# Two token mixers, then a product-key expert layer with final normalisation

A Trainium2 kernel in raw Bass, and a series of changes to it. Each change is traced through the code, then its result is given.

Five engine streams run in one block and are ordered only by counting semaphores. SP and Pool load weights, the tensor engine multiplies, and the scalar and vector engines evacuate, split and normalise. The expert phase makes 32 steps (4 token tiles of 128 by 8 heads) of 16 experts each. For each expert, Pool gathers rows into one of 8 `ring` slots, the vector engine forms a dot product in place, the scalar engine applies Gelu, the vector engine builds a scaled diagonal in `diag`, and the tensor engine accumulates that diagonal times the expert's second half into two PSUM banks. Between dots the vector engine selects the next steps' keys and indices in small pieces separated by drains, while `slot_free` returns ring slots to Pool.

## The inputs

The reference program's inputs, by name, type and shape:

~~~text
x: float32 [1, 512, 1024]
ln_g: float32 [1, 1024]
ln_b: float32 [1, 1024]
pool_w_in: float32 [1, 1024, 4096]
pool_w_grp: float32 [1, 4, 512, 512]
pool_scale: float32 [1, 2048]
pool_w_out: float32 [1, 2048, 1024]
nsa_w_in: float32 [0, 1024, 3632]
nsa_cmp_pos_k: float32 [0, 32, 64]
nsa_cmp_w1_k: float32 [0, 2048, 256]
nsa_cmp_w2_k: float32 [0, 256, 64]
nsa_cmp_pos_v: float32 [0, 32, 64]
nsa_cmp_w1_v: float32 [0, 2048, 256]
nsa_cmp_w2_v: float32 [0, 256, 64]
nsa_w_out: float32 [0, 1024, 1024]
c_2: float32 [1, 1024]
w_ada_2: float32 [1, 1024, 6144]
b_ada_2: float32 [1, 6144]
norm1_g_2: float32 [1, 1024]
w_in_2: float32 [1, 1024, 2560]
conv_a_w_2: float32 [1, 3, 512]
conv_b_w_2: float32 [1, 4, 512]
conv_b_b_2: float32 [1, 512]
w_r_2: float32 [1, 8, 64, 64]
b_r_2: float32 [1, 8, 64]
w_i_2: float32 [1, 8, 64, 64]
b_i_2: float32 [1, 8, 64]
lru_lambda_2: float32 [1, 8, 64]
gn_a_2: float32 [1, 512]
gn_b_2: float32 [1, 512]
w_out_2: float32 [1, 1024, 1024]
norm2_g_2: float32 [1, 1024]
w_q_2: float32 [1, 1024, 1024]
sub_keys_2: float32 [1, 8, 2, 128, 64]
expert_u_2: float32 [1, 16384, 1024]
expert_v_2: float32 [1, 16384, 1024]
final_g_2: float32 [1024]
~~~

## The kernel

This version passes the check below. Parts that the changes do not touch are left out, as marked.

~~~python
import concourse.bass as bass
from concourse import mybir
from contextlib import ExitStack
P = 128
T = 512
NT = T // P
DM = 1024
KD = DM // P
WINDOWS = (2, 4, 8, 16)
NG = len(WINDOWS)
GC = 4
PAD = 16
NKP = NG * GC
ADA_W = 512
ADA_K = KD // 2
PAIRS = (2, 3, 3, 2)
PAIR0 = (0, 2, 5, 8, 10)
NPAIR = 12
ADA_RING = 2
ADA_ACC = 3
WSLOTS = 4
NIN = NG * 8
NWO = 16
NRES = 6
NSEQ = NIN + NWO - NRES
FIRST2 = NIN + NWO
NJ = 4
XR, GR, GCT, XA, GB = range(5)
HEADS = 8
TOPK = 16
NKEYS = 128
DKH = 64
RING = 8
EARLY = 3
STEPS = NT * HEADS
SLOTS = HEADS * TOPK
LN_EPS = 1e-5
EPS = 1e-6
ALPHA = 2.0 ** 0.25
LOWEST = -3.0e38
C_C, C_SCALE = 0, 8
C_CONVA, C_CONVB = 24, 36
C_CBB, C_BR, C_BI, C_LAM, C_GNA, C_GNB, NPAR = 52, 56, 60, 64, 68, 72, 76
def mixers_and_peer(nc, x, xT, par, ln_g, ln_b, w_in, w_grp, w_out, w_ada, b_ada, norm1, w_in2,
                    w_r, w_i, w_out2, norm2, w_q, keysT, experts, final_g, out):
    f32, u32, f32r = mybir.dt.float32, mybir.dt.uint32, mybir.dt.float32r
    ALU, ACT, AX = mybir.AluOpType, mybir.ActivationFunctionType, mybir.AxisListType
    with ExitStack() as ctx:
        def sb(name, shape, dt=f32):
            return ctx.enter_context(nc.sbuf_tensor(name, shape, dt))
        def sem(name):
            return ctx.enter_context(nc.semaphore(name))
        XRES = (nc.sbuf_base + 31) // 32 * 32
        xres = sb("xres", [P, NT, DM])
        ada = sb("ada", [P, 6, DM])
        LNW = (nc.sbuf_base + 31) // 32 * 32
        lnw = sb("lnw", [P, 2, DM])
        ident = sb("ident", [P, P])
        ones = sb("ones", [P, P])
        headmean = sb("headmean", [P, P])
# ... lines 61 to 67 left out
        KB = 256
        ARENA = (nc.sbuf_base + 31) // 32 * 32
        arena = sb("arena", [P, 156 * KB])
        def view(kb, n):
            at = int(kb * KB)
            return arena[:, at:at + n]
        def parts(name, kb, slots, n):
            t = nc.alloc_sbuf_tensor_at(name, [P, slots, 2, n], f32r, offset=ARENA + int(kb * 1024))
            return t
# ... lines 77 to 127 left out
        def hl_of(n):
            if NSEQ <= n < FIRST2:
                i = n - NSEQ
                return wres_hl[:, i, :, :] if i < 4 else wres2_hl[:, i - 4, :, :]
            r = n % WSLOTS
            if r < WSLOTS - 1:
                return w_hl[:, r, :, :]
            return w_hl_lnw[:, :, :] if n < NSEQ else w_hl_top[:, :, :]
        def raw_of(n):
            if NSEQ <= n < FIRST2:
                i = n - NSEQ
                return view((76 + 8 * i if i < 4 else 60 + 8 * (i - 4)) + 4, DM)
            r = n % WSLOTS
            if r < WSLOTS - 1:
                return view(32 + 8 * r + 4, DM)
            return lnw[:, 1, :] if n < NSEQ else view(152, DM)
        def raw_arrival(n):
            if n < NSEQ:
                return raw_arr[n % WSLOTS], 16 * (n // WSLOTS + 1)
            if n < FIRST2:
                return res_arr[n - NSEQ], 16
            return raw2_arr[n % WSLOTS], 16 * ((n - FIRST2) // WSLOTS + 1)
        def mm_count(n):
            return n + 1 if n < NSEQ else n + 1 - NRES
        def ada_bank(p):
            if p >= PAIR0[NG]:
                return ps[6 + p - PAIR0[NG]]
            g = max(g for g in range(NG) if PAIR0[g] <= p)
            return ps[4 + p - PAIR0[g]]
# ... lines 157 to 165 left out
        esum = sb("esum", [P, 1])
        idx = sb("idx", [P, 2, TOPK], u32)
        ps = [ctx.enter_context(nc.psum_tensor(f"ps{i}", [P, T], f32)) for i in range(8)]
        par_in, bada_in, x_in, ln_in = map(sem, ("par_in", "bada_in", "x_in", "ln_in"))
# ... lines 170 to 198 left out
        gates_mm = sem("gates_mm")
        norm_mm = sem("norm_mm")
        xr_copied, gg_ready, gc_copied, sig_ready, sq_ready = map(
            sem, ("xr_copied", "gg_ready", "gc_copied", "sig_ready", "sq_ready"))
        cx_ready, yb_ready, ya_ready, yT_ready = map(sem, ("cx_ready", "yb_ready", "ya_ready", "yT_ready"))
        v_ready = sem("v_ready")
        tanh_ready = sem("tanh_ready")
        om_ready, om_root = sem("om_ready"), sem("om_root")
        var_ready, row_ready, root_ready = sem("var_ready"), sem("row_ready"), sem("root_ready")
        rn_ready = sem("rn_ready")
        h2n_ready = sem("h2n_ready")
        y2_mm, y2_read, h2_ready, h2_tr, h2T_ready = map(
            sem, ("y2_mm", "y2_read", "h2_ready", "h2_tr", "h2T_ready"))
        q_mm, q_copied, score_mm, score_ready = map(sem, ("q_mm", "q_copied", "score_mm", "score_ready"))
        arr = [sem(f"arr{r}") for r in range(RING)]
        slot_free = sem("slot_free")
        pool_go = sem("pool_go")
        vec_go = sem("vec_go")
        best_ready, exp_ready, idx_ready = map(sem, ("best_ready", "exp_ready", "idx_ready"))
        dots_done, gelu_done, diag_ready = map(sem, ("dots_done", "gelu_done", "diag_ready"))
        tile_mm, tile_read = sem("tile_mm"), sem("tile_read")
        out_ready, out_stored, outb_free = sem("out_ready"), sem("out_stored"), sem("outb_free")
        def score_out(h, c):
            return ps[6 + c][:, h % 2 * NKEYS:(h % 2 + 1) * NKEYS]
        block = ctx.enter_context(nc.Block())
        def row_on_all(row):
            return row.rearrange("(a n) -> a n", a=1).to_broadcast([P, DM])
        @block.sync
        def _(sp):
            def load_chunk(n):
                if n < NSEQ:
# ... lines 230 to 235 left out
                elif n < FIRST2:
                    src = w_out[n - NIN, :, :]
                else:
                    src = w_in2[(n - FIRST2) // 5, (n - FIRST2) % 5, :, :]
                sp.dma_start(raw_of(n), src).then_inc(raw_arrival(n)[0], 16)
# ... lines 241 to 268 left out
            for e in range(2):
                r = slice(64 * e, 64 * e + 64)
                sp.dma_start(bdr[r, :, r], w_r[e, :, :, :]).then_inc(bd_in, 16)
                sp.dma_start(bdi[r, :, r], w_i[e, :, :, :]).then_inc(bd_in, 16)
            sp.dma_start(keys.rearrange("p h n -> p (h n)"), keysT).then_inc(keys_in, 16)
            for n in range(FIRST2 + WSLOTS, FIRST2 + 5 * NJ):
                load_chunk(n)
                if n == FIRST2 + 6:
                    sp.wait_ge(h1_tr, NT)
                    sp.dma_start(wout2.rearrange("p k f -> p (k f)"), w_out2).then_inc(wout2_in, 16)
            sp.wait_ge(w_mm, mm_count(FIRST2 + 5 * NJ - 1))
            sp.dma_start(wq.rearrange("p k f -> p (k f)"), w_q).then_inc(wq_in, 16)
            sp.wait_ge(h2_ready, NT)
            sp.dma_start(fing, row_on_all(final_g)).then_inc(fing_in, 16)
            with sp.Fori(0, NT, 1) as t:
                for half in range(2):
                    sp.wait_ge(out_ready, 2 * t + half + 1)
                    c = slice(half * T, (half + 1) * T)
                    sp.dma_start(out[bass.ds(t * P, P), c], outb[:, c]).then_inc(out_stored, 16)
                sp.wait_ge(out_stored, 32 * t + 32)
                sp.sem_inc(outb_free, 1)
        @block.gpsimd
        def _(pool):
            nc.gpsimd.memset(ident[:, :], 0.0).then_inc(consts, 1)
            nc.gpsimd.memset(ones[:, :], 1.0).then_inc(consts, 1)
            nc.gpsimd.iota(iota16[:, :], pattern=[[1, TOPK]], base=0, channel_multiplier=0,
                           allow_small_or_imprecise_dtypes=True).then_inc(consts, 1)
            nc.gpsimd.iota(invcnt[:, :], pattern=[[1, PAD]], base=1, channel_multiplier=0,
                           allow_small_or_imprecise_dtypes=True).then_inc(consts, 1)
            pool.wait_ge(consts, 4)
            nc.gpsimd.affine_select(out=ident[:, :], in_=ident[:, :], compare_op=ALU.not_equal, fill=1.0,
                                    base=0, pattern=[[-1, P]], channel_multiplier=1).then_inc(consts, 1)
            def load_ada(b):
                if b >= ADA_RING:
                    pool.wait_ge(ada_acc, b - ADA_RING + 1)
                pool.dma_start(adaring[:, b % ADA_RING, :, :].rearrange("p k f -> p (k f)"),
                               w_ada[b, :, :]).then_inc(ada_arr[b % ADA_RING], 16)
            def load_grp(g):
                if g:
                    pool.wait_ge(grp_mm, GC * g)
                pool.dma_start(wgrp.rearrange("p c d -> p (c d)"), w_grp[g, :, :]).then_inc(grp_arr, 16)
            pool.wait_ge(x_hi, KD)
            load_ada(0)
            load_ada(1)
            load_grp(0)
            for n in range(6):
                pool.dma_start(ada[:, n, :], row_on_all(b_ada[n * DM:(n + 1) * DM])).then_inc(bada_in, 16)
            pool.dma_start(ntmp, row_on_all(norm1)).then_inc(ntmp_in, 16)
            for b in range(ADA_RING, 2 * NPAIR):
                load_ada(b)
                for g in range(1, NG):
                    if b == 2 * PAIR0[g] + 1:
                        load_grp(g)
                if b == 2 * PAIR0[2] + 3:
                    pool.wait_ge(ada_added, 4)
                    pool.dma_start(ntmp, row_on_all(norm2)).then_inc(ntmp_in, 16)
            pool.wait_ge(yout_mm, NT)
            nc.gpsimd.memset(bdr, 0.0).then_inc(bd_zero, 1)
            nc.gpsimd.memset(bdi, 0.0).then_inc(bd_zero, 1)
            pool.wait_ge(w_mm, mm_count(FIRST2 + 5 * NJ - 1))
            with pool.Fori(0, STEPS // 2, 1) as i:
                for e in range(2):
                    pool.wait_ge(idx_ready, 2 * i + e + 1)
                    pool.sem_inc(pool_go, 1)
                    for n in range(TOPK):
                        pool.wait_ge(slot_free, 2 * TOPK * i + TOPK * e + n + 1)
                        pool.sem_inc(pool_go, 1)
                        nc.gpsimd.indirect_dma_start(
                            ring[:, n % RING, :], None, experts,
                            bass.IndirectOffsetOnAxis(ap=idx[:, e, n:n + 1], axis=0)).then_inc(arr[n % RING], 16)
        @block.tensor
        def _(pe):
            mm = nc.tensor.matmul
            def split_mm(dst, lhs, rhs, first, final):
                mm(dst, lhsT=lhs[0], rhs=rhs[0], start=first, stop=False)
                mm(dst, lhsT=lhs[0], rhs=rhs[1], start=False, stop=False)
                return mm(dst, lhsT=lhs[1], rhs=rhs[0], start=False, stop=final)
            def chunk_mm(dst, w, x_hl, tok=slice(0, T), x_ready=None):
                for k in range(KD):
                    if x_ready is not None:
                        pe.wait_ge(x_ready, k + 1)
                    c = slice(k * P, (k + 1) * P)
                    last = split_mm(dst[:, tok], (w[:, 0, c], w[:, 1, c]), (x_hl[:, k, 0, tok], x_hl[:, k, 1, tok]),
                                    k == 0, k == KD - 1)
                if tok.stop == T:
                    last.then_inc(w_mm, 1)
            pe.wait_ge(consts, 5)
            pe.wait_ge(vconsts, 1)
            def sum_ada(p):
                pe.wait_ge(ada_acc, 2 * p + 2)
                mm(ada_bank(p)[:, :], lhsT=ones[:, :], rhs=adaacc[:, p % ADA_ACC, :], start=True,
                   stop=True).then_inc(acc_mm, 1)
            for g in range(NG):
                for s in range(2 * GC):
                    pe.wait_ge(lo_ready, 8 * g + s + 1)
                    if g and s < GC:
                        pe.wait_ge(yin_ready, GC * (g - 1) + s + 1)
                    if g and s >= GC:
                        pe.wait_ge(z_ready, GC * (g - 1) + s - GC + 1)
                        if s - GC < PAIRS[g - 1]:
                            pe.wait_ge(ada_added, PAIR0[g - 1] + s - GC + 1)
                    chunk_mm(ps[s], hl_of(8 * g + s), xT_hl, x_ready=x_lo if g == 0 and s == 0 else None)
                for d in range(GC):
                    for c in range(GC):
# ... lines 373 to 381 left out
            def wout_mm(c, t, first, final):
                bank = ps[4 * (c // 8) + t]
                w = hl_of(NIN + c)
                for i in range(2):
                    k, f = 2 * (c % 8) + i, slice(i * T, (i + 1) * T)
                    tok = slice(t * P, (t + 1) * P)
                    last = split_mm(bank[:, :], (yin_hi[:, k, tok], yin_lo[:, k, tok]), (w[:, 0, f], w[:, 1, f]),
                                    first and i == 0, final and i == 1)
                return last
            for c in range(NWO - NRES):
# ... lines 392 to 410 left out
            def transpose_h1(t):
                pe.wait_ge(h1_ready, t + 1)
                for k in range(KD):
                    bank = ps[t] if k < 4 else ps[4 + t]
                    last = nc.tensor.transpose(bank[:, (k % 4) * P:(k % 4 + 1) * P],
                                               h1tmp[:, t % 2, k * P:(k + 1) * P], ident[:, :])
                last.then_inc(h1_tr, 1)
# ... lines 418 to 425 left out
            def head_means(n):
                pe.wait_ge(sq_ready, n + 1)
                if n:
                    pe.wait_ge(rn_ready, n)
                mm(ps[7][:, :], lhsT=headmean[:, :], rhs=(sqb if n % 2 == 0 else sqa)[:, 0:T],
                   start=True, stop=True).then_inc(norm_mm, 1)
            pe.wait_ge(h1_lo, 2 * NT)
            read_by = {XR: xr_copied, GR: gg_ready, GCT: gc_copied, XA: v_ready, GB: ya_ready}
            for j in range(NJ):
                for s in range(5):
# ... lines 436 to 444 left out
                    if s == GR:
                        pe.wait_ge(bd_in, 64)
                        pe.wait_ge(cx_ready, j + 1)
                        if j:
                            pe.wait_ge(sig_ready, 2 * j)
                        mm(ps[5][:, :], lhsT=bdr[:, j, :], rhs=cx[:, 0:T], start=True, stop=True).then_inc(gates_mm, 1)
                        mm(ps[6][:, :], lhsT=bdi[:, j, :], rhs=cx[:, 0:T], start=True, stop=True).then_inc(gates_mm, 1)
            def wout2_mm(t, half, early):
                for n, k in enumerate(k for k in range(KD) if (k % NJ < NJ - 1) == early):
                    last = mm(ps[2 * t + half][:, :], lhsT=yT[:, k, t * P:(t + 1) * P],
                              rhs=wout2[:, k, half * T:(half + 1) * T], start=early and n == 0,
                              stop=not early and n == 1)
                if not early:
                    last.then_inc(y2_mm, 1)
            pe.wait_ge(yT_ready, 2 * NJ - 2)
            pe.wait_ge(wout2_in, 16)
            wout2_mm(0, 0, True)
            head_means(2 * NJ - 2)
            head_means(2 * NJ - 1)
            pe.wait_ge(gc_copied, NJ)
            pe.wait_ge(v_ready, NJ)
            wout2_mm(0, 1, True)
            wout2_mm(1, 0, True)
            pe.wait_ge(yT_ready, 2 * NJ)
            wout2_mm(0, 0, False)
            wout2_mm(0, 1, False)
            wout2_mm(1, 1, True)
            wout2_mm(1, 0, False)
            wout2_mm(1, 1, False)
            def transpose_h2(src, bank):
                for k in range(KD):
                    last = nc.tensor.transpose(ps[bank + k // 4][:, (k % 4) * P:(k % 4 + 1) * P],
                                               src[:, k * P:(k + 1) * P], ident[:, :])
                last.then_inc(h2_tr, 1)
            def query(h, bank):
                for k in range(KD):
                    last = mm(ps[bank][:, 0:P], lhsT=wq[:, k, (h % HEADS) * P:(h % HEADS + 1) * P],
                              rhs=h2T[:, k, :], start=(k == 0), stop=(k == KD - 1))
                last.then_inc(q_mm, 1)
            def score(h, bank):
                for c in range(2):
                    r = slice(DKH * c, DKH * c + DKH)
                    last = mm(ps[bank + c][:, 0:NKEYS], lhsT=qT[r, h % 2, :], rhs=keys[r, h % HEADS, :],
                              start=True, stop=True)
                last.then_inc(score_mm, 1)
            pe.wait_ge(h2_ready, 1)
            transpose_h2(h2[:, 0, :], 0)
            pe.wait_ge(wq_in, 16)
            pe.wait_ge(keys_in, 16)
            pe.wait_ge(h2T_ready, 2)
            query(0, 0)
            query(1, 1)
            pe.wait_ge(q_copied, 1)
            score(0, 6)
            pe.sem_inc(slot_free, EARLY)
            wout2_mm(2, 0, True)
            pe.wait_ge(q_copied, 2)
            pe.wait_ge(y2_read, 2)
            score(1, 2)
            wout2_mm(2, 0, False)
            wout2_mm(2, 1, True)
            wout2_mm(2, 1, False)
            pe.wait_ge(score_ready, 2)
            for half in range(2):
                for early in (True, False):
                    wout2_mm(3, half, early)
            pe.wait_ge(y2_mm, 2 * NT)
            pe.sem_inc(slot_free, RING - EARLY)
            pe.wait_ge(y2_read, NT)
            pe.sem_inc(tile_read, 2)
            pe.wait_ge(vconsts, 2)
            with pe.Fori(0, NT, 1) as t:
                pe.wait_ge(tile_read, 2 * t + 2)
                for e in range(HEADS):
                    h = e + 2
                    for n in range(TOPK):
                        pe.wait_ge(diag_ready, t * (HEADS * TOPK) + TOPK * e + n + 1)
                        for half in range(2):
                            last = mm(ps[half][:, :], lhsT=diag[:, n % RING, :],
                                      rhs=ring[:, n % RING, DM + half * T:DM + (half + 1) * T],
                                      start=(e == 0 and n == 0), stop=(e == HEADS - 1 and n == TOPK - 1))
                            if e == HEADS - 1 and n == TOPK - 1 and half == 0:
                                last.then_inc(tile_mm, 1)
                        last.then_inc(slot_free, 1)
                        if n == 1:
                            if h == HEADS:
                                pe.wait_ge(h2T_ready, 2 * t + 4)
                            query(h, 2 + h % 2)
                        if n == 4:
                            pe.wait_ge(q_copied, HEADS * t + h + 1)
                            pe.wait_ge(score_ready, 2 * HEADS * t + 2 * (h - 1))
                            for c in range(2):
                                r = slice(DKH * c, DKH * c + DKH)
                                last = mm(score_out(h, c), lhsT=qT[r, h % 2, :], rhs=keys[r, h % HEADS, :],
                                          start=True, stop=True)
                            last.then_inc(score_mm, 1)
                        if n == 5 and h == HEADS - 1:
                            pe.wait_ge(h2n_ready, t + 1)
                            transpose_h2(h2next, 2)
        @block.scalar
        def _(act):
            def hi_part(n):
                act.wait_ge(*raw_arrival(n))
                nc.scalar.copy(hl_of(n)[:, 0, :], raw_of(n)).then_inc(hi_ready, 1)
# ... lines 549 to 556 left out
            def grp_hi_parts(g, *chunks):
                for c in chunks:
                    act.wait_ge(grp_arr, 16 * g + 16)
                    if g:
                        act.wait_ge(grp_mm, GC * g)
                    nc.scalar.copy(wgrp_hi[:, c, :], wgrp[:, c, :]).then_inc(grp_hi, 1)
                    act.wait_ge(m_ready, GC * g + c + 1)
                    nc.scalar.copy(pooled_hi[:, c, :], pooled[:, c, :]).then_inc(grp_hi, 1)
            for g in range(NG):
                for s in range(GC):
# ... lines 567 to 570 left out
                    nc.scalar.copy(upad[:, s, PAD:], ps[s][:, :]).then_inc(u_ready, 1)
                    if g == 0 and s == 1:
                        act.wait_ge(lam_one, 1)
                        nc.scalar.activation(lscr[:, 0, :], lscr[:, 0, :], ACT.Exp, scale=-1.0).then_inc(lam_exp, 1)
# ... lines 575 to 587 left out
            def yin_hi_part(c):
                act.wait_ge(yin_ready, c + 1)
                nc.scalar.copy(yin_hi[:, c, :], yin[:, c, :]).then_inc(yin_hi_ready, 1)
# ... lines 591 to 597 left out
            def root_of_squares(row, junk, nth):
                act.wait_ge(row_ready, nth)
                nc.scalar.activation(junk, row, ACT.Square, accum_out=stats[:, 14:15])
                act.drain()
                nc.scalar.activation(stats[:, 14:15], stats[:, 14:15], ACT.Sqrt, scale=1.0 / DM,
                                     bias=stats[:, 15:16]).then_inc(root_ready, 1)
            def h1_hi_part(t):
                act.wait_ge(h1_tr, t + 1)
                for b in range(2):
                    k, tok = slice(4 * b, 4 * b + 4), slice(t * P, (t + 1) * P)
                    nc.scalar.copy(h1T_hl[:, k, 0, tok],
                                   ps[4 * b + t][:, :].rearrange("p (k f) -> p k f", k=4)).then_inc(h1_hi, 1)
# ... lines 610 to 621 left out
            def head_root(n):
                act.wait_ge(norm_mm, n + 1)
                if n:
                    act.wait_ge(yT_ready, n)
                nc.scalar.activation(rn[:, 0:T], ps[7][:, :], ACT.Sqrt, bias=stats[:, 15:16]).then_inc(rn_ready, 1)
            def next_hi(i):
                if i + 3 < 5 * NJ:
                    hi_part(FIRST2 + i + 3)
# ... lines 630 to 666 left out
            def copy_h2T(nth, bank):
                act.wait_ge(h2_tr, nth)
                for b in range(2):
                    nc.scalar.copy(h2T[:, 4 * b:4 * b + 4, :],
                                   ps[bank + b][:, :].rearrange("p (k f) -> p k f", k=4)).then_inc(h2T_ready, 1)
            def copy_q(h, bank, nth):
                act.wait_ge(q_mm, nth)
                nc.scalar.copy(qT[:, h % 2, :], ps[bank][:, 0:P]).then_inc(q_copied, 1)
            def copy_score(bank, nth):
                act.wait_ge(score_mm, nth)
                for c in range(2):
                    nc.scalar.copy(cur[:, c, :], ps[bank + c][:, 0:NKEYS]).then_inc(score_ready, 1)
            root_of_squares(xres[:, 0, :], junk2, NT + 1)
            copy_h2T(1, 0)
            root_of_squares(xres[:, 1, :], junk2, NT + 2)
            copy_q(0, 0, 1)
            copy_score(6, 1)
            copy_q(1, 1, 2)
            act.wait_ge(best_ready, 1)
            nc.scalar.activation(best[:, :], best[:, :], ACT.Exp, accum_out=esum[:, :]).then_inc(exp_ready, 1)
            act.wait_ge(idx_ready, 1)
            copy_score(2, 2)
            root_of_squares(xres[:, 2, :], junk2, NT + 3)
            root_of_squares(xres[:, 3, :], junk2, NT + 4)
            act.wait_ge(vconsts, 2)
            def act_step(step, parity, switch=None, row=None):
                for n in range(TOPK):
                    act.wait_ge(dots_done, step * TOPK + n + 1)
                    nc.scalar.activation(acts[:, parity, n:n + 1], dots[:, parity, n:n + 1], ACT.Gelu).then_inc(gelu_done, 1)
                    if n == 3:
                        copy_q(parity, 2 + parity, step + 3)
                        act.wait_ge(best_ready, step + 2)
                        nc.scalar.activation(best[:, :], best[:, :], ACT.Exp, accum_out=esum[:, :]).then_inc(exp_ready, 1)
                    if n == 6:
                        act.wait_ge(score_mm, step + 3)
                        for c in range(2):
                            nc.scalar.copy(cur[:, c, :], score_out(parity, c)).then_inc(score_ready, 1)
                    if n == 2 and row is not None:
                        root_of_squares(outb, junk2, row)
                    if n == 9 and switch is not None:
                        copy_h2T(switch + 2, 2)
            act_step(0, 0)
            act_step(1, 1)
            with act.Fori(0, NT - 1, 1) as t:
                act.wait_ge(h2_tr, t + 1)
                nc.scalar.copy(h2next, h2[:, t + 1, :]).then_inc(h2n_ready, 1)
                for e in range(2, HEADS + 2):
                    act_step(t * HEADS + e, e % 2, t if e == HEADS - 3 else None,
                             t + 2 * NT + 1 if e == HEADS + 1 else None)
            act.wait_ge(h2_tr, NT)
            nc.scalar.copy(h2next, h2[:, NT, :]).then_inc(h2n_ready, 1)
            for e in range(2, HEADS):
                act_step((NT - 1) * HEADS + e, e % 2, NT - 1 if e == HEADS - 3 else None)
            root_of_squares(outb, junk2, 3 * NT)
        @block.vector
        def _(dve):
# ... lines 723 to 732 left out
            dve.drain()
            dve.sem_inc(vconsts, 1)
            def lo_part(n):
                dve.wait_ge(hi_ready, n + 1)
                tt(hl_of(n)[:, 1, :], raw_of(n), hl_of(n)[:, 0, :].bitcast(f32), ALU.subtract).then_inc(lo_ready, 1)
# ... lines 738 to 752 left out
            def lam_tail(part):
                if part == 0:
                    dve.wait_ge(lam_exp, 1)
                    ts(lscr[:, 0, :], lscr[:, 0, :], 1.0, None, ALU.add).then_inc(lam_one, 1)
                if part == 1:
                    dve.wait_ge(lam_ln, 1)
                    tt(lrate[:, :], lscr[:, 0, :], lscr[:, 1, :], ALU.add)
                    dve.drain()
                    ts(lrate[:, :], lrate[:, :], -4.0, None, ALU.mult).then_inc(lrate_ready, 1)
            def ada_half(b):
                p, dst = b // 2, adaacc[:, b // 2 % ADA_ACC, :]
# ... lines 764 to 774 left out
            def ada_add(p):
                dve.wait_ge(acc_mm, p + 1)
                q, c = p // 2, slice(p % 2 * ADA_W, (p % 2 + 1) * ADA_W)
                dst = ada[:, q, c]
                dve.wait_ge(bada_in, 96)
                last = tt(dst, ada_bank(p)[:, :], dst, ALU.add)
                if q in (1, 4):
                    dve.wait_ge(ntmp_in, 16 if q == 1 else 32)
                    dve.drain()
                    last = stt(dst, dst, 1.0, ntmp[:, c], ALU.add, ALU.mult)
                last.then_inc(ada_added, 1)
# ... lines 786 to 803 left out
            def yin_lo_part(c):
                dve.wait_ge(yin_hi_ready, c + 1)
                tt(yin_lo[:, c, :], yin[:, c, :], yin_hi[:, c, :].bitcast(f32), ALU.subtract).then_inc(yin_lo_ready, 1)
            def split_grp(g, c):
                for n, (dst, src, hi) in enumerate(((wgrp_lo, wgrp, wgrp_hi), (pooled_lo, pooled, pooled_hi))):
                    dve.wait_ge(grp_hi, 2 * GC * g + 2 * c + n + 1)
                    last = tt(dst[:, c, :], src[:, c, :], hi[:, c, :].bitcast(f32), ALU.subtract)
                last.then_inc(grp_lo, 1)
            def gated(g, d):
                c = GC * g + d
                dve.wait_ge(grp_mm, c + 1)
                dve.wait_ge(z_ready, c + 1)
                stt(yin[:, c, :], ps[d][:, :], pars[:, C_SCALE + c:C_SCALE + c + 1], zs[:, d, :],
                    ALU.mult, ALU.mult).then_inc(yin_ready, 1)
# ... lines 818 to 862 left out
            def first_half(t):
                row = xres[:, t, 0:T]
                stt(row, row, ALPHA, ps[t][:, :], ALU.mult, ALU.add)
                dve.drain()
                nc.vector.bn_stats(lnst[:, t, 0:6], row)
# ... lines 868 to 875 left out
            def inverse_root(col, nth):
                dve.wait_ge(root_ready, nth)
                nc.vector.reciprocal(stats[:, col:col + 1], stats[:, col:col + 1])
                dve.drain()
            def h1_lo_part(t):
                for b in range(2):
                    dve.wait_ge(h1_hi, 2 * t + b + 1)
                    k, tok = slice(4 * b, 4 * b + 4), slice(t * P, (t + 1) * P)
                    tt(h1T_hl[:, k, 1, tok], ps[4 * b + t][:, :].rearrange("p (k f) -> p k f", k=4),
                       h1T_hl[:, k, 0, tok].bitcast(f32), ALU.subtract).then_inc(h1_lo, 1)
# ... lines 886 to 915 left out
            def par(col, j):
                return pars[:, col + j:col + j + 1]
            def head_norm(n):
                j = n // 2
                y, gn, k = (gg, C_GNB, NJ + j) if n % 2 == 0 else (ya, C_GNA, j)
                dve.wait_ge(rn_ready, n + 1)
                nc.vector.reciprocal(rn[:, 0:T], rn[:, 0:T])
                dve.drain()
                stt(yT[:, k, :], y[:, 0:T], par(gn, j), rn[:, 0:T], ALU.mult, ALU.mult).then_inc(yT_ready, 1)
            def next_lo(i):
                if i < 5 * NJ:
                    lo_part(FIRST2 + i)
            for j in range(NJ):
# ... lines 929 to 955 left out
                dve.drain()
                ts(o, o, 0.0, None, ALU.max).then_inc(om_ready, 1)
                next_lo(5 * j + 5)
                dve.wait_ge(w_mm, NSEQ + 5 * j + XA + 1)
# ... lines 960 to 963 left out
                ca = ya[:, 0:T]
                ts(ca, vp[:, 0:T], pars[:, w:w + 1], None, ALU.mult)
                for k in range(1, 3):
                    dve.drain()
# ... lines 968 to 988 left out
                dve.drain()
                tt(row, row, xtmp, ALU.add).then_inc(row_ready, 1)
                dve.drain()
                tt(hrow, row, ada[:, 4, :], ALU.mult)
                inverse_root(14, 2 * NT + t + 1)
                stt(hrow, hrow, stats[:, 14:15], ada[:, 3, :], ALU.mult, ALU.add).then_inc(h2_ready, 1)
            make_h2(0)
            make_h2(1)
            cf = cand.rearrange("p a b -> p (a b)")
            def key_piece(c, piece):
                dve.drain()
                if piece == 0:
                    nc.vector.max(topv[:, c, 0:8], cur[:, c, :])
                    dve.drain()
                    nc.vector.max_index(topi[:, c, 0:8], topv[:, c, 0:8], cur[:, c, :])
                if piece == 1:
                    nc.vector.match_replace(rest[:, 0:NKEYS], topv[:, c, 0:8], cur[:, c, :], LOWEST)
                    dve.drain()
                    nc.vector.max(topv[:, c, 8:16], rest[:, 0:NKEYS])
                if piece == 2:
                    nc.vector.max_index(topi[:, c, 8:16], topv[:, c, 8:16], rest[:, 0:NKEYS])
                    dve.drain()
                    ts(topf[:, c, :], topi[:, c, :], float(NKEYS) if c == 0 else 1.0, None, ALU.mult)
            def pair_piece(piece):
                dve.drain()
                if piece == 0:
                    tt(cand, topv[:, 0, :].unsqueeze(2).to_broadcast([P, TOPK, TOPK]),
                       topv[:, 1:2, :].to_broadcast([P, TOPK, TOPK]), ALU.add)
                    dve.drain()
                    nc.vector.max(best[:, 0:8], cf)
                if piece == 1:
                    nc.vector.max_index(bpos[:, 0:8], best[:, 0:8], cf)
                if piece == 2:
                    nc.vector.match_replace(rest, best[:, 0:8], cf, LOWEST)
                    dve.drain()
                    nc.vector.max(best[:, 8:16], rest)
                if piece == 3:
                    nc.vector.max_index(bpos[:, 8:16], best[:, 8:16], rest)
                    nc.vector.tensor_copy(top1[:, :], best[:, 0:1])
                if piece == 4:
                    ts(best[:, :], best[:, :], top1[:, 0:1], None, ALU.subtract).then_inc(best_ready, 1)
                    ts(ab[:, :, 0], bpos[:, :], 4, None, ALU.logical_shift_right)
                    ts(ab[:, :, 1], bpos[:, :], TOPK - 1, None, ALU.bitwise_and)
                    dve.drain()
                    nc.vector.tensor_copy(abf[:, :, :], ab[:, :, :])
            def index_piece(piece, to):
                dve.drain()
                if piece == 0:
                    tt(hot, abf[:, :, :].unsqueeze(3).to_broadcast([P, TOPK, 2, TOPK]),
                       iota16[:, :].unsqueeze(1).unsqueeze(1).to_broadcast([P, TOPK, 2, TOPK]), ALU.is_equal)
                if piece == 1:
                    tt(hot, hot, topf[:, :, :].unsqueeze(1).to_broadcast([P, TOPK, 2, TOPK]), ALU.mult)
                if piece == 2:
                    nc.vector.tensor_reduce(idxf, hot.rearrange("p k c a -> p k (c a)"), AX.X, ALU.add)
                if piece == 3:
                    nc.vector.tensor_copy(idx[:, to, :], idxf).then_inc(idx_ready, 1)
            def gate_piece(to):
                nc.vector.reciprocal(esum[:, :], esum[:, :])
                dve.drain()
                ts(gate[:, to, :], best[:, :], esum[:, 0:1], None, ALU.mult)
                dve.drain()
            dve.wait_ge(score_ready, 2)
# ... lines 1051 to 1068 left out
            dve.drain()
            dve.sem_inc(vconsts, 1)
            dve.sem_inc(outb_free, 1)
            nc.vector.tensor_copy(h2cur, h2[:, 0, :])
            dve.drain()
            def output(t, piece):
                c = slice(piece % 2 * T, (piece % 2 + 1) * T)
                if piece < 2:
                    if piece == 0:
                        dve.wait_ge(outb_free, t + 1)
                        dve.sem_inc(vec_go, 1)
                        dve.wait_ge(tile_mm, t + 1)
                    else:
                        dve.wait_ge(slot_free, (t + 1) * SLOTS + RING)
                    tt(outb[:, c], ps[piece][:, :], ada[:, 5, c], ALU.mult).then_inc(tile_read, 1)
                elif piece < 4:
                    dve.drain()
                    last = tt(outb[:, c], outb[:, c], xres[:, t, c], ALU.add)
                    if piece == 3:
                        last.then_inc(row_ready, 1)
                else:
                    if piece == 4:
                        dve.wait_ge(fing_in, 16)
# ... lines 1092 to 1094 left out
            def two_steps(s0, done=None):
                for e in range(2):
                    step = s0 + e
                    for n in range(TOPK):
                        dve.wait_ge(arr[n % RING], step * (16 * TOPK // RING) + 16 * (n // RING + 1))
                        urow = ring[:, n % RING, 0:DM]
                        nc.vector.tensor_tensor_reduce(
                            out=urow, in0=urow, in1=h2cur, scale=1.0, scalar=0.0, op0=ALU.mult,
                            op1=ALU.add, accum_out=dots[:, e, n:n + 1]).then_inc(dots_done, 1)
                        if n < 3:
                            pair_piece(n + 2)
                        elif n < 7:
                            index_piece(n - 3, 1 - e)
                        elif n == 7:
                            dve.wait_ge(exp_ready, step + 2)
                            dve.sem_inc(vec_go, 1)
                            gate_piece(1 - e)
                        else:
                            if n == 8:
                                dve.wait_ge(score_ready, 2 * step + 6)
                                dve.sem_inc(vec_go, 1)
                            if n < 14:
                                key_piece((n - 8) // 3, (n - 8) % 3)
                            else:
                                pair_piece(n - 14)
                        dve.wait_ge(gelu_done, step * TOPK + n + 1)
                        ts(diag[:, n % RING, :], ident[:, :], acts[:, e, n:n + 1], gate[:, e, n:n + 1],
                           ALU.mult, ALU.mult).then_inc(diag_ready, 1)
                        if done is not None:
                            for piece in beside.get((e, n), ()):
                                output(done, piece)
            two_steps(0)
            with dve.Fori(0, NT - 1, 1) as t:
                with dve.Fori(0, HEADS // 2 - 1, 1) as i:
                    two_steps(t * HEADS + i * 2 + 2)
                dve.drain()
                nc.vector.tensor_copy(h2cur, h2[:, t + 1, :])
                dve.drain()
                two_steps(t * HEADS + HEADS, done=t)
            with dve.Fori(0, HEADS // 2 - 1, 1) as i:
                two_steps(i * 2 + (NT - 1) * HEADS + 2)
            for piece in range(6):
                output(NT - 1, piece)
_OUT = (1, T, DM)
def kernel(**inputs):
    import numpy as np
    import concourse.bacc as bacc
    from concourse.bass_utils import run_bass_kernel_spmd
    a = {k: np.asarray(v) for k, v in inputs.items()}
    def channels(v):
        v = v.reshape(-1, v.shape[-1] // P, P)
        return v.transpose(2, 1, 0).reshape(P, -1)
    def k_major(w):
        return w.reshape(-1, P, w.shape[-1]).transpose(1, 0, 2).reshape(P, -1)
# ... lines 1149 to 1153 left out
    arrays = {
        "x": a["x"][0],
        "xT": a["x"][0].T,
        "par": np.concatenate([
            channels(a["c_2"]), channels(a["pool_scale"]), channels(a["conv_a_w_2"][0]),
            channels(a["conv_b_w_2"][0]), channels(a["conv_b_b_2"]), channels(a["b_r_2"].reshape(1, -1)),
            channels(a["b_i_2"].reshape(1, -1)), channels(a["lru_lambda_2"].reshape(1, -1)), channels(a["gn_a_2"]),
            channels(a["gn_b_2"])], axis=1),
        "ln_g": a["ln_g"][0], "ln_b": a["ln_b"][0],
        "w_in": w_in,
        "w_grp": a["pool_w_grp"][0].reshape(NG, GC, P, T).transpose(0, 2, 1, 3).reshape(NG, P, GC * T),
        "w_out": a["pool_w_out"][0].reshape(8, 2, P, 2, T).transpose(3, 0, 2, 1, 4).reshape(NWO, P, DM),
        "w_ada": w_ada,
        "b_ada": a["b_ada_2"][0], "norm1": a["norm1_g_2"][0],
        "w_in2": w_in2,
        "w_r": a["w_r_2"][0].reshape(NJ, 2, 64, 64).transpose(1, 2, 0, 3),
        "w_i": a["w_i_2"][0].reshape(NJ, 2, 64, 64).transpose(1, 2, 0, 3),
        "w_out2": k_major(a["w_out_2"][0]), "norm2": a["norm2_g_2"][0],
        "w_q": k_major(a["w_q_2"][0]),
        "keysT": a["sub_keys_2"][0].transpose(1, 3, 0, 2).reshape(P, HEADS * NKEYS),
        "experts": np.concatenate([a["expert_u_2"][0], a["expert_v_2"][0]], axis=1),
        "final_g": a["final_g_2"],
    }
    nc = bacc.Bacc("TRN2", target_bir_lowering=False, num_devices=1)
    feeds, args = {}, []
    for name, v in arrays.items():
        v = np.ascontiguousarray(v)
        feeds[f"in_{name}"] = v
        args.append(nc.dram_tensor(f"in_{name}", v.shape, mybir.dt.from_np(v.dtype), kind="ExternalInput").ap())
    args.append(nc.dram_tensor("out_x", (T, DM), mybir.dt.float32, kind="ExternalOutput").ap())
    mixers_and_peer(nc, *args)
    r = run_bass_kernel_spmd(nc, [feeds], core_ids=[0])
    return r.results[0]["out_x"].reshape(_OUT)
~~~

## The check

Each version is built for the chip and then run in the instruction-level simulator with its race detector on. The run must end, and the outputs must be finite and agree with the reference within bounds. A version can fail by a data race (a PSUM bank conflict among them), a semaphore race, a deadlock, NaN or inf, wrong values, a read of memory that it has not written, or a refusal by the build. The simulator fills memory that was never written with NaN and refuses most reads of bytes that still belong to an earlier tile.

## Change 1, to the kernel above

~~~diff
--- before.py
+++ after.py
@@ -1001,7 +1001,6 @@
                     nc.vector.max(topv[:, c, 0:8], cur[:, c, :])
                     dve.drain()
                     nc.vector.max_index(topi[:, c, 0:8], topv[:, c, 0:8], cur[:, c, :])
-                if piece == 1:
                     nc.vector.match_replace(rest[:, 0:NKEYS], topv[:, c, 0:8], cur[:, c, :], LOWEST)
                     dve.drain()
                     nc.vector.max(topv[:, c, 8:16], rest[:, 0:NKEYS])
~~~

The change merges the second stage of `key_piece` into the first, so `match_replace` and the second `max` run directly after the first `max_index`, and piece 1 is left with only its opening drain. Two things are to be checked: whether `match_replace` finds `topv[:, c, 0:8]` and `cur` settled where it now stands, and whether every earlier reader of `rest` has finished before piece 0 overwrites it.

In piece 0, `nc.vector.max(topv[:, c, 0:8], cur[:, c, :])` is followed by `dve.drain()`, then `max_index`, then `match_replace`. The Trainium skill's page "PSUM — Partial Sum Buffer" says that a drain waits for the engine to go fully idle, so the eight maxima are in `topv` before either reader starts. The `max_index` between them writes only `topi`. For `cur`, `dve.wait_ge(score_ready, 2 * step + 6)` at n == 8 covers both halves: two `copy_score` calls add 4 and each `act_step` adds 2. The next copy into `cur` waits for the dot of n = 6 in the following step, behind n = 13. Both inputs are settled.

`rest` is read by `pair_piece(2)` and `pair_piece(3)` at n = 0 and 1, by the second `max` in piece 0 itself at n = 8 and 11, and by `max_index` in piece 2 at n = 10 and 13. Piece 0 now writes it at n = 8 and 11. `pair_piece(4)` opens with a drain at n = 2, which settles the first two readers. `key_piece(1, 0)` opens with a drain at n = 11, which settles the n = 8 and n = 10 readers. Each write comes after its earlier readers. The upper half of `topv`, also written one position earlier now, was last read by `pair_piece(0)` at n = 14 of the step before, with further drains between.

Verdict: it passes the check.

Result: the version passed the check.

## Change 2, to the kernel above

~~~diff
--- before.py
+++ after.py
@@ -42,7 +42,7 @@
 C_CONVA, C_CONVB = 24, 36
 C_CBB, C_BR, C_BI, C_LAM, C_GNA, C_GNB, NPAR = 52, 56, 60, 64, 68, 72, 76
 def mixers_and_peer(nc, x, xT, par, ln_g, ln_b, w_in, w_grp, w_out, w_ada, b_ada, norm1, w_in2,
-                    w_r, w_i, w_out2, norm2, w_q, keysT, experts, final_g, out):
+                    w_r, w_i, w_out2, norm2, w_q, keysT, expert_u, expert_v, final_g, out):
     f32, u32, f32r = mybir.dt.float32, mybir.dt.uint32, mybir.dt.float32r
     ALU, ACT, AX = mybir.AluOpType, mybir.ActivationFunctionType, mybir.AxisListType
     with ExitStack() as ctx:
@@ -211,6 +211,7 @@
             sem, ("y2_mm", "y2_read", "h2_ready", "h2_tr", "h2T_ready"))
         q_mm, q_copied, score_mm, score_ready = map(sem, ("q_mm", "q_copied", "score_mm", "score_ready"))
         arr = [sem(f"arr{r}") for r in range(RING)]
+        v_arr = [sem(f"v_arr{r}") for r in range(RING)]
         slot_free = sem("slot_free")
         pool_go = sem("pool_go")
         vec_go = sem("vec_go")
@@ -326,16 +327,28 @@
             nc.gpsimd.memset(bdr, 0.0).then_inc(bd_zero, 1)
             nc.gpsimd.memset(bdi, 0.0).then_inc(bd_zero, 1)
             pool.wait_ge(w_mm, mm_count(FIRST2 + 5 * NJ - 1))
-            with pool.Fori(0, STEPS // 2, 1) as i:
+            def gather_pair(i, opens):
                 for e in range(2):
                     pool.wait_ge(idx_ready, 2 * i + e + 1)
                     pool.sem_inc(pool_go, 1)
                     for n in range(TOPK):
-                        pool.wait_ge(slot_free, 2 * TOPK * i + TOPK * e + n + 1)
+                        k = TOPK * e + n
+                        if opens and k < RING:
+                            pool.wait_ge(slot_free, k + 1)
+                        else:
+                            pool.wait_ge(dots_done, 2 * TOPK * i + (k - RING + 1))
                         pool.sem_inc(pool_go, 1)
                         nc.gpsimd.indirect_dma_start(
-                            ring[:, n % RING, :], None, experts,
+                            ring[:, n % RING, 0:DM], None, expert_u,
                             bass.IndirectOffsetOnAxis(ap=idx[:, e, n:n + 1], axis=0)).then_inc(arr[n % RING], 16)
+                        pool.wait_ge(slot_free, 2 * TOPK * i + (k + 1))
+                        pool.sem_inc(pool_go, 1)
+                        nc.gpsimd.indirect_dma_start(
+                            ring[:, n % RING, DM:], None, expert_v,
+                            bass.IndirectOffsetOnAxis(ap=idx[:, e, n:n + 1], axis=0)).then_inc(v_arr[n % RING], 16)
+            gather_pair(0, True)
+            with pool.Fori(1, STEPS // 2, 1) as i:
+                gather_pair(i, False)
         @block.tensor
         def _(pe):
             mm = nc.tensor.matmul
@@ -518,6 +531,7 @@
                 for e in range(HEADS):
                     h = e + 2
                     for n in range(TOPK):
+                        pe.wait_ge(v_arr[n % RING], t * (HEADS * TOPK // RING * 16) + 16 * (TOPK // RING * e + n // RING + 1))
                         pe.wait_ge(diag_ready, t * (HEADS * TOPK) + TOPK * e + n + 1)
                         for half in range(2):
                             last = mm(ps[half][:, :], lhsT=diag[:, n % RING, :],
@@ -1117,6 +1131,8 @@
                                 key_piece((n - 8) // 3, (n - 8) % 3)
                             else:
                                 pair_piece(n - 14)
+                        dve.wait_ge(slot_free, step * TOPK + n + 1)
+                        dve.sem_inc(vec_go, 1)
                         dve.wait_ge(gelu_done, step * TOPK + n + 1)
                         ts(diag[:, n % RING, :], ident[:, :], acts[:, e, n:n + 1], gate[:, e, n:n + 1],
                            ALU.mult, ALU.mult).then_inc(diag_ready, 1)
@@ -1171,7 +1187,7 @@
         "w_out2": k_major(a["w_out_2"][0]), "norm2": a["norm2_g_2"][0],
         "w_q": k_major(a["w_q_2"][0]),
         "keysT": a["sub_keys_2"][0].transpose(1, 3, 0, 2).reshape(P, HEADS * NKEYS),
-        "experts": np.concatenate([a["expert_u_2"][0], a["expert_v_2"][0]], axis=1),
+        "expert_u": a["expert_u_2"][0], "expert_v": a["expert_v_2"][0],
         "final_g": a["final_g_2"],
     }
     nc = bacc.Bacc("TRN2", target_bir_lowering=False, num_devices=1)
~~~

The change splits each expert gather into a U half paced by `dots_done` and a V half paced by `slot_free`, peels the first pair, and adds waits on `v_arr` and `slot_free`. Two things are to be checked: whether each U gather's `dots_done` threshold covers the last use of its `ring` half, and whether all gathers reading `idx[:, to, :]` have completed before `index_piece` rewrites it.

The half `ring[:, n % RING, 0:DM]` is used by the in-place `tensor_tensor_reduce`, which increments `dots_done`; the matmuls read from column `DM` on. U gather K = 32i + k waits for `dots_done` of K - 7, the count that dot K - 8, the slot's previous tenant, produces: 25 for K = 32. The first eight use the `slot_free` credits, 3 + 5. V gather K waits for `slot_free` of K + 1, hence matmul K - 8. The vector engine's added wait on the same count protects `diag`; before the change, `arr` already implied that count in the same iteration, so nothing new can block.

`index_piece(3, 1 - e)` at n = 6 of step s rewrites the indices of step s - 1, whose 16 U gathers the vector engine awaited through `arr`. For the V gathers, its `gelu_done` wait at n = 5 lies behind `copy_q` at n == 3 on the scalar queue, strict FIFO by the Trainium skill's page "TensorE: Matmul & The Clock Gate". `copy_q` waits for `q_mm` of s + 3, from a query issued after n == 1 of step s and after every `v_arr` wait of step s - 1. All 32 gathers have completed.

Verdict: it passes the check.

Result: the version passed the check.

## Change 3, to the kernel above

~~~diff
--- before.py
+++ after.py
@@ -42,7 +42,7 @@
 C_CONVA, C_CONVB = 24, 36
 C_CBB, C_BR, C_BI, C_LAM, C_GNA, C_GNB, NPAR = 52, 56, 60, 64, 68, 72, 76
 def mixers_and_peer(nc, x, xT, par, ln_g, ln_b, w_in, w_grp, w_out, w_ada, b_ada, norm1, w_in2,
-                    w_r, w_i, w_out2, norm2, w_q, keysT, experts, final_g, out):
+                    w_r, w_i, w_out2, norm2, w_q, keysT, expert_u, expert_v, final_g, out):
     f32, u32, f32r = mybir.dt.float32, mybir.dt.uint32, mybir.dt.float32r
     ALU, ACT, AX = mybir.AluOpType, mybir.ActivationFunctionType, mybir.AxisListType
     with ExitStack() as ctx:
@@ -211,6 +211,7 @@
             sem, ("y2_mm", "y2_read", "h2_ready", "h2_tr", "h2T_ready"))
         q_mm, q_copied, score_mm, score_ready = map(sem, ("q_mm", "q_copied", "score_mm", "score_ready"))
         arr = [sem(f"arr{r}") for r in range(RING)]
+        v_arr = [sem(f"v_arr{r}") for r in range(RING)]
         slot_free = sem("slot_free")
         pool_go = sem("pool_go")
         vec_go = sem("vec_go")
@@ -331,11 +332,16 @@
                     pool.wait_ge(idx_ready, 2 * i + e + 1)
                     pool.sem_inc(pool_go, 1)
                     for n in range(TOPK):
+                        pool.wait_ge(dots_done, 2 * TOPK * i + TOPK * e + n + 1)
+                        pool.sem_inc(pool_go, 1)
+                        nc.gpsimd.indirect_dma_start(
+                            ring[:, n % RING, 0:DM], None, expert_u,
+                            bass.IndirectOffsetOnAxis(ap=idx[:, e, n:n + 1], axis=0)).then_inc(arr[n % RING], 16)
                         pool.wait_ge(slot_free, 2 * TOPK * i + TOPK * e + n + 1)
                         pool.sem_inc(pool_go, 1)
                         nc.gpsimd.indirect_dma_start(
-                            ring[:, n % RING, :], None, experts,
-                            bass.IndirectOffsetOnAxis(ap=idx[:, e, n:n + 1], axis=0)).then_inc(arr[n % RING], 16)
+                            ring[:, n % RING, DM:], None, expert_v,
+                            bass.IndirectOffsetOnAxis(ap=idx[:, e, n:n + 1], axis=0)).then_inc(v_arr[n % RING], 16)
         @block.tensor
         def _(pe):
             mm = nc.tensor.matmul
@@ -497,6 +503,7 @@
             pe.wait_ge(q_copied, 1)
             score(0, 6)
             pe.sem_inc(slot_free, EARLY)
+            pe.sem_inc(dots_done, EARLY)
             wout2_mm(2, 0, True)
             pe.wait_ge(q_copied, 2)
             pe.wait_ge(y2_read, 2)
@@ -510,6 +517,7 @@
                     wout2_mm(3, half, early)
             pe.wait_ge(y2_mm, 2 * NT)
             pe.sem_inc(slot_free, RING - EARLY)
+            pe.sem_inc(dots_done, RING - EARLY)
             pe.wait_ge(y2_read, NT)
             pe.sem_inc(tile_read, 2)
             pe.wait_ge(vconsts, 2)
@@ -518,6 +526,7 @@
                 for e in range(HEADS):
                     h = e + 2
                     for n in range(TOPK):
+                        pe.wait_ge(v_arr[n % RING], t * (HEADS * TOPK // RING * 16) + 16 * (TOPK // RING * e + n // RING + 1))
                         pe.wait_ge(diag_ready, t * (HEADS * TOPK) + TOPK * e + n + 1)
                         for half in range(2):
                             last = mm(ps[half][:, :], lhsT=diag[:, n % RING, :],
@@ -691,7 +700,7 @@
             act.wait_ge(vconsts, 2)
             def act_step(step, parity, switch=None, row=None):
                 for n in range(TOPK):
-                    act.wait_ge(dots_done, step * TOPK + n + 1)
+                    act.wait_ge(dots_done, step * TOPK + RING + n + 1)
                     nc.scalar.activation(acts[:, parity, n:n + 1], dots[:, parity, n:n + 1], ACT.Gelu).then_inc(gelu_done, 1)
                     if n == 3:
                         copy_q(parity, 2 + parity, step + 3)
@@ -1171,7 +1180,7 @@
         "w_out2": k_major(a["w_out_2"][0]), "norm2": a["norm2_g_2"][0],
         "w_q": k_major(a["w_q_2"][0]),
         "keysT": a["sub_keys_2"][0].transpose(1, 3, 0, 2).reshape(P, HEADS * NKEYS),
-        "experts": np.concatenate([a["expert_u_2"][0], a["expert_v_2"][0]], axis=1),
+        "expert_u": a["expert_u_2"][0], "expert_v": a["expert_v_2"][0],
         "final_g": a["final_g_2"],
     }
     nc = bacc.Bacc("TRN2", target_bir_lowering=False, num_devices=1)
~~~

The change splits each expert gather into U and V halves, paces the U half by `dots_done`, has the tensor engine add `RING` credits to it, and shifts the scalar engine's threshold. Two things are to be checked: whether the matmul reading `diag[:, n % RING, :]` is finished before the vector engine rewrites that slot, and whether each `dots_done` threshold identifies the intended event with two engines incrementing it.

The `diag` slot written at position K was last read by matmul K - 8. The write stands behind `arr` for U gather K, issued after V gather K - 1, whose `slot_free` wait is for K: 8 credits and matmul pairs 0 to K - 9. At K = 13 this covers pairs 0 to 4, and the `score_ready` wait at n == 8 also reaches only the tensor engine's n == 4. Matmul 5 may still be reading `diag[:, 5, :]`. That is a second fault, at the fourteenth dot.

`dots_done` now has two writers: the tensor engine adds 3, then 5 after `pe.wait_ge(y2_mm, 2 * NT)`, and the vector engine adds one per dot. U gather 0 needs 1, so the first grant starts it, and `arr[0]` then releases the first dot. U gather 3 waits for 4, meant as the second grant. From 3, the five credits give 8, but one dot gives 4, and both satisfy it. The first dot depends on gather 0, not on Pool passing the wait for gather 3. The threshold therefore names two unordered events, a semaphore race met at the first dot, before K = 13.

Verdict: it fails with a semaphore race.

Result: the version failed with a semaphore race.

~~~text
SemaphoreRace: DVE (I-8129) increments semaphore 213:dots_done from 8 to 9 and is not ordered after Pool (I-378)'s wait for it >= 4, which can be met by PE (I-2985) (incremented it to 8) and also by this update: on hardware the wait may pass after either.
~~~

## Change 4, to the kernel above

~~~diff
--- before.py
+++ after.py
@@ -1005,7 +1005,7 @@
                     nc.vector.match_replace(rest[:, 0:NKEYS], topv[:, c, 0:8], cur[:, c, :], LOWEST)
                     dve.drain()
                     nc.vector.max(topv[:, c, 8:16], rest[:, 0:NKEYS])
-                if piece == 2:
+                    dve.drain()
                     nc.vector.max_index(topi[:, c, 8:16], topv[:, c, 8:16], rest[:, 0:NKEYS])
                     dve.drain()
                     ts(topf[:, c, :], topi[:, c, :], float(NKEYS) if c == 0 else 1.0, None, ALU.mult)
~~~

The change moves the last stage of `key_piece` into piece 1 behind a new drain, leaving piece 2 with only its opening drain. Two things are to be checked: whether the second `max_index` reads settled `topv[:, c, 8:16]` and `rest`, and whether the earlier write of `topf[:, c, :]` comes after `index_piece` has finished reading the previous values.

Piece 1 now runs `match_replace`, a drain, `max` into `topv[:, c, 8:16]`, the new drain, `max_index`, another drain, and the `ts` into `topf`. The Trainium skill's page "VectorE: DVE Perf Modes" warns that the engine's automatic flush does not make a same-engine read-after-write safe, so the explicit drains matter. `max_index` stands one explicit drain after the writer of `topv[:, c, 8:16]` and two after the writer of `rest`. The `ts` reads `topi`: its upper half is drained just before, and its lower half, written in piece 0, is drained by piece 1's opening. Every input is settled.

`topf[:, 0, :]` is now written at n = 9 instead of 10, and `topf[:, 1, :]` at n = 12 instead of 13. The reader is `index_piece(1, to)`, called at n = 4 because `index_piece(n - 3, 1 - e)` covers n = 3 to 6. `index_piece(2, to)` opens with a drain at n = 5, so the previous values are consumed four positions before the first rewrite. The new values are next read at n = 4 of the following step, beyond several drains, and are the same numbers.

Verdict: it passes the check.

Result: the version passed the check.

## Change 5, to the kernel above

~~~diff
--- before.py
+++ after.py
@@ -1117,6 +1117,8 @@
                                 key_piece((n - 8) // 3, (n - 8) % 3)
                             else:
                                 pair_piece(n - 14)
+                        dve.wait_ge(slot_free, step * TOPK + n + 1)
+                        dve.sem_inc(vec_go, 1)
                         dve.wait_ge(gelu_done, step * TOPK + n + 1)
                         ts(diag[:, n % RING, :], ident[:, :], acts[:, e, n:n + 1], gate[:, e, n:n + 1],
                            ALU.mult, ALU.mult).then_inc(diag_ready, 1)
~~~

The change makes the vector engine wait on `slot_free` and increment `vec_go` before the `gelu_done` wait that precedes each `diag` write. Two things are to be checked: whether `slot_free` can reach `step * TOPK + n + 1` without the matmul that needs this same `diag` write, and whether no wait depends on the number of `vec_go` increments.

Let K be `step * TOPK + n`. The tensor engine gives `slot_free` 3 + 5 = 8 credits before its `Fori`, then one for each matmul pair. Reaching K + 1 takes pairs 0 to K - 8, or credits alone when K is below 8. Pair K, which waits for this `diag` write through `diag_ready` of K + 1, is not among them. Moreover, the same iteration opens with the wait on `arr[n % RING]` for gather K, and Pool issued that gather after `pool.wait_ge(slot_free, 2 * TOPK * i + TOPK * e + n + 1)`. With step = 2i + e this is the same K + 1, so the new wait is already met on arrival and closes no circle.

`vec_go` gains 32 × 16 = 512 increments from the vector engine. The loops running beside `two_steps` wait on other names: Pool on `idx_ready` and `slot_free`; the tensor engine on `tile_read`, `diag_ready`, `h2T_ready`, `q_copied`, `score_ready` and `h2n_ready`; the scalar engine on `dots_done`, `q_mm`, `best_ready`, `score_mm`, `row_ready` and `h2_tr`; SP on `out_ready` and `out_stored`. The added increments therefore release none of their waits early.

Verdict: it passes the check.

Result: the version passed the check.
